# A change to a kernel

A Trainium2 kernel in raw Bass. Each change is traced through the code before it is run; then its result is given, and at the end why.

## The inputs

From the reference program:

~~~python
D_MODEL = 1024
BATCH = 1
SEQ = 512
DEPTH = 2
D_MIX = D_MODEL
CA = D_MIX // 2
A_GROUPS = 8
CONV_WIDTH = 31
CB = D_MIX // 2
GB = 4
DB = CB // GB
CHUNK = 128
N_HEADS = 16
HEAD_DIM = D_MIX // N_HEADS
Q_BLOCK = 128
D_FF = 2816
N_EVEN = (DEPTH + 1) // 2
N_ODD = DEPTH // 2
EPS = 1e-6
kernel_name = "hybrid_conv_gmlp_stickbreaking_macaron"
_drawn_inputs = setup_inputs
def setup_inputs(seed: int = 0) -> dict:
    key = jax.random.key(seed)
    ks = iter(jax.random.split(key, 32))
    f32 = jnp.float32
    def nrm(shape, fan_in):
        return jax.random.normal(next(ks), shape, f32) * (fan_in ** -0.5)
    def gain(shape):
        return 1.0 + 0.02 * jax.random.normal(next(ks), shape, f32)
    def bias(shape, s=0.02):
        return s * jax.random.normal(next(ks), shape, f32)
    return {
        "x": jax.random.normal(next(ks), (BATCH, SEQ, D_MODEL), f32),
        "g_ffn1": gain((DEPTH, D_MODEL)),
        "w_ffn1_gate": nrm((DEPTH, D_MODEL, D_FF), D_MODEL),
        "w_ffn1_up": nrm((DEPTH, D_MODEL, D_FF), D_MODEL),
        "w_ffn1_down": nrm((DEPTH, D_FF, D_MODEL), D_FF),
        "g_mix": gain((DEPTH, D_MODEL)),
        "w_in_ab": nrm((N_EVEN, D_MODEL, 2 * CA + 2 * CB), D_MODEL),
        "conv_w": nrm((N_EVEN, CONV_WIDTH, CA), CONV_WIDTH),
        "conv_b": bias((N_EVEN, CA)),
        "ln_a_g": gain((N_EVEN, CA)),
        "ln_a_b": bias((N_EVEN, CA)),
        "ln_v_g": gain((N_EVEN, GB, DB)),
        "ln_v_b": bias((N_EVEN, GB, DB)),
        "sp_w": nrm((N_EVEN, GB, CHUNK, CHUNK), CHUNK),
        "sp_b": 1.0 + bias((N_EVEN, GB, CHUNK), 0.1),
        "w_out_ab": nrm((N_EVEN, CA + CB, D_MODEL), CA + CB),
        "w_qkv": nrm((N_ODD, D_MODEL, 3 * D_MIX), D_MODEL),
        "w_o": nrm((N_ODD, D_MIX, D_MODEL), D_MIX),
        "g_ffn2": gain((DEPTH, D_MODEL)),
        "w_ffn2_gate": nrm((DEPTH, D_MODEL, D_FF), D_MODEL),
        "w_ffn2_up": nrm((DEPTH, D_MODEL, D_FF), D_MODEL),
        "w_ffn2_down": nrm((DEPTH, D_FF, D_MODEL), D_FF),
        "g_final": gain((D_MODEL,)),
    }
def setup_inputs(seed=0):
    import zlib
    import numpy as np
    out = dict(_drawn_inputs(seed))
    spreads = {}
    factors = {'g_ffn1': 4.817,
     'g_mix': 2.753,
     'conv_b': 3.974,
     'ln_a_g': 7.214,
     'ln_a_b': 7.502,
     'ln_v_g': 7.275,
     'ln_v_b': 7.749,
     'g_ffn2': 6.987,
     'g_final': 2.824}
    for name, (base, spread) in spreads.items():
        noise = np.random.default_rng([zlib.crc32(name.encode()), seed]).standard_normal(out[name].shape)
        drawn = base * np.exp(spread * noise) if base else spread * noise
        out[name] = __import__('jax').numpy.asarray(drawn.astype(out[name].dtype))
    for name, factor in factors.items():
        out[name] = (out[name] * factor).astype(out[name].dtype)
    return out
~~~

## The kernel

This version passes the check below. Parts that the changes do not touch are left out, as marked.

~~~python
from contextlib import ExitStack
import concourse.bass as bass
from concourse import mybir
F32 = mybir.dt.float32
F32R = mybir.dt.float32r
ALU = mybir.AluOpType
ACT = mybir.ActivationFunctionType
AX = mybir.AxisListType
P = 128
S = 512
D = 1024
DT = D // P
# ... lines 13 to 16 left out
CA = 512
CT = CA // P
TAPS = 31
PAD = TAPS - 1
GB = 4
# ... lines 22 to 27 left out
HF = FT // 2
# ... lines 29 to 41 left out
RING = 4
GROUP = 4
TAIL = 2
RING_AT = [1, 2, 3, 0]
DOWN_AT = [(r + 3) % RING for r in RING_AT]
# ... lines 47 to 53 left out
NORM_CONV, NORM_ATT, NORM_FINAL = 1, 4, 6
Q1B, Q1A, Q2A, Q2B = range(4)
PAIRS = [(0, 2), (2, 3), (3, 4)]
PARTS = 2 * len(PAIRS) + 2
SQUARED = {NORM_CONV: 0, NORM_ATT: 1, NORM_FINAL: 2}
GAIN_ROW = [0, 2 * DT, 4 * DT, DT, 3 * DT, 5 * DT, 6 * DT]
ROW_LN_G, ROW_LN_B, ROW_CONV_B = 7 * DT, 7 * DT + CT, 7 * DT + 2 * CT
# ... lines 61 to 68 stand in the diff
FIN = [(0, 0, 4), (0, 1, 5), (0, 2, 6), (0, 3, 7), (1, 0, 1), (1, 1, 2), (1, 2, 3), (1, 3, 4)]
EXP_LN_SET = 6
def trunk_kernel(nc, x, g_ffn1, w_ffn1_gate, w_ffn1_up, w_ffn1_down, g_mix, w_in_ab, conv_w, conv_b,
                 ln_a_g, ln_a_b, ln_v_g, ln_v_b, sp_w, sp_b, w_out_ab, w_qkv, w_o, g_ffn2,
                 w_ffn2_gate, w_ffn2_up, w_ffn2_down, g_final, out):
    ctx = ExitStack()
    with ctx:
        def sb(name, shape, dt=F32, scope=ctx):
            return scope.enter_context(nc.sbuf_tensor(name, shape, dt))
        def sem(name):
            return ctx.enter_context(nc.semaphore(name))
# ... lines 80 to 92 left out
        ident = sb("ident", [P, P])
        params = sb("params", [P, PARAM_ROWS])
        taps = sb("taps", [P, TAPS * CT])
        eps_col = sb("eps_col", [P, 1])
        eps_root = sb("eps_root", [P, 1])
        ps = ctx.enter_context(nc.psum_tensor("ps", [P, 8, 512], F32))
# ... lines 99 to 102 left out
        with ExitStack() as ffn_scope:
# ... lines 104 to 106 left out
            chain = sb("chain", [P, 2, 1024], scope=ffn_scope)
            x_sums = sb("x_sums", [P, 2, KH, HS], scope=ffn_scope)
            hid = sb("hid", [P, FT, S], scope=ffn_scope)
        with ExitStack() as evict_scope:
            copies = sb("copies", [P, 4, 2, HS], scope=evict_scope)
            act_in = sb("act_in", [P, 2, 2, S], scope=evict_scope)
        mixer_scope = ExitStack()
        xg_hi = sb("xg_hi", [P, DT, S], F32R, mixer_scope)
        xg_lo = sb("xg_lo", [P, DT, S], F32R, mixer_scope)
        with ExitStack() as conv_scope:
            a_pad = sb("a_pad", [P, CT, PAD + S], scope=conv_scope)
            y = sb("y", [P, CT, S], scope=conv_scope)
            v_mean = sb("v_mean", [P, TT, GB], scope=conv_scope)
            v_stat = sb("v_stat", [P, TT, GB], scope=conv_scope)
            v_rstd = sb("v_rstd", [P, TT, GB], scope=conv_scope)
            rinv2 = sb("rinv2", [P, TT], scope=conv_scope)
            g_buf = sb("g_buf", [P, 2, S], scope=conv_scope)
            sp_rows = sb("sp_rows", [P, GB, P], scope=conv_scope)
            sp_hi = sb("sp_hi", [P, GB, P], F32R, conv_scope)
            sp_lo = sb("sp_lo", [P, GB, P], F32R, conv_scope)
            sp_bias = sb("sp_bias", [P, GB, P], scope=conv_scope)
# ... lines 128 to 145 stand in the diff
            qk_f = sb("qk_f", [P, S], scope=att_scope)
            qk_hi = sb("qk_hi", [P, 2, 2, S], F32R, att_scope)
            qk_lo = sb("qk_lo", [P, 2, 2, S], F32R, att_scope)
            prob = sb("prob", [P, SCORES], scope=att_scope)
            prob_hi = sb("prob_hi", [P, SCORES], F32R, att_scope)
            prob_lo = sb("prob_lo", [P, SCORES], F32R, att_scope)
            keep = sb("keep", [P, SCORES], scope=att_scope)
            keep_hi = sb("keep_hi", [P, SCORES], F32R, att_scope)
            keep_lo = sb("keep_lo", [P, SCORES], F32R, att_scope)
            o_att = sb("o_att", [P, DT, S], scope=att_scope)
# ... lines 156 to 158 left out
        with ExitStack() as end:
            out_tok = sb("out_tok", [P, TT, D], scope=end)
# ... lines 161 to 213 left out
        dve_step = sem("dve_step")
        act_step = sem("act_step")
        a_gate_scaled = sem("a_gate_scaled")
        a_val_scaled = sem("a_val_scaled")
        a_sigmoid = sem("a_sigmoid")
# ... lines 219 to 229 stand in the diff
        v_squared = sem("v_squared")
        v_stat_made = sem("v_stat_made")
        v_std_made = sem("v_std_made")
        v_rstd_made = sem("v_rstd_made")
        sp_summed = sem("sp_summed")
# ... lines 235 to 237 left out
        sp_ready = sem("sp_ready")
        u_scaled = sem("u_scaled")
        mixed = sem("mixed")
        b_made = sem("b_made")
        b_hi_made = sem("b_hi_made")
        b_lo_made = sem("b_lo_made")
        conv_made = sem("conv_made")
        y_mean_sum = sem("y_mean_sum")
# ... lines 246 to 304 left out
        class Step:
# ... lines 306 to 314 left out
            def first(self):
                return self.i is None and self.f == 0
            def bank(self, n):
# ... lines 318 to 331 left out
        def three(pe, to, a_hi, a_lo, b_hi, b_lo, start, stop=False):
            pe.matmul(to, a_hi, b_hi, start=start, stop=False, skip_group_check=True)
            pe.matmul(to, a_hi, b_lo, start=False, stop=False, skip_group_check=True)
            return pe.matmul(to, a_lo, b_hi, start=False, stop=stop, skip_group_check=True)
# ... lines 336 to 343 left out
        def _(sp):
# ... lines 345 to 361 left out
            def load_chain(n, step, first=W11):
                sp.dma_start(step.chain().rearrange("p (k f) -> p k f", k=KH),
                             gate_block(n, first, step)).then_inc(chain_loaded[step.f % 2], 16)
# ... lines 365 to 438 left out
            for n in range(4):
                k0 = CT if n < 2 else 0
# ... lines 441 to 450 left out
            for n in range(4):
                k0 = 4 * (n // 2)
# ... lines 453 to 461 left out
        def _(pe):
# ... lines 463 to 500 left out
            def gate_item(n, step, item):
# ... lines 502 to 511 left out
                gate_pass(n, item, step.bank(n), range(KH), 2).then_inc(item_used, 1)
            def first_part(n, item, ks, made):
                bank = Step(0).bank(n)
# ... lines 515 to 551 left out
            def down_item(n, e, at):
                part, slot = PART_S2 + e % 2, (DOWN_AT[n] + e) % RING
# ... lines 554 to 563 left out
            def ffn(n):
# ... lines 565 to 570 left out
                for e in range(FT - TAIL):
# ... lines 572 to 576 left out
                    first = GROUP * (e // HF)
# ... lines 578 to 622 left out
            pe.transpose(ps[:, GROUP, 0:PARAM_ROWS], param_rows[:, :], ident[0:PARAM_ROWS, 0:PARAM_ROWS])
            pe.transpose(ps[:, GROUP, P:P + TAPS * CT], conv_rows[:, :], ident[0:TAPS * CT, 0:TAPS * CT]).then_inc(turned, 1)
# ... lines 625 to 627 left out
            for i in range(CT):
                pe.wait_ge(w_lo_made, c0 + i + 1)
                if i >= 2:
                    pe.wait_ge(a_val_scaled, i - 1)
                s = i % 2
                first = i == 0
                pair_chunk(slot_of(c0 + i), (2 * s, 2 * s + 1), NORM_CONV if first else None, first,
                           NORM_CONV if first else None)
            pe.wait_ge(mixer_params, 16 * 2)
            pe.wait_ge(a_val_scaled, 3)
            for g in range(GB):
                mm = pe.transpose(ps[:, 0, g * P:(g + 1) * P], sp_rows[:, g, :], ident[:, :])
            mm.then_inc(turned, 1)
            pe.wait_ge(rms_made, NORM_CONV + 1)
# ... lines 642 to 664 stand in the diff
                if i == 1:
                    pe.wait_ge(sp_shift_made, 1)
                pair_chunk(slot_of(c0 + 6 + i), (2 * i, 2 * i + 1))
            pe.wait_ge(v_centred, TT)
            for g in range(GB):
                for t in range(TT):
                    pe.wait_ge(v_n_lo_made, t + 1)
                    mm = three(pe, ps[:, 4 + g, t * P:(t + 1) * P], v_n_hi[:, t, g * P:(g + 1) * P],
# ... lines 673 to 697 stand in the diff
                    elif n == 1 and m == 3:
                        pe.wait_ge(y_std_made, 1)
                    for k in range(4):
                        if n < 2:
                            pe.wait_ge(b_lo_made, k + 1)
                            hi_part, lo_part = b_hi[:, k, :], b_lo[:, k, :]
# ... lines 704 to 706 left out
                        mm = three(pe, ps[:, j, :], *tile(slot_of(c0 + 8 + n), 4 * k + m), hi_part, lo_part,
# ... lines 708 to 778 left out
            def out_tile(q, bank, k_from=0, k_to=4):
                n, k0 = q // 4, 4 * (q // 8)
                pe.wait_ge(w_lo_made, c0 + 13 + n)
                for k in range(k_from, k_to):
                    pe.wait_ge(o_lo_made, k0 + k + 1)
# ... lines 784 to 843 left out
        def _(act):
            steps = [0]
            def step(ins):
                steps[0] += 1
                ins.then_inc(act_step, 1)
                act.wait_ge(act_step, steps[0])
            def split_static(c):
                act.wait_ge(w_loaded[c % 2], 32 * (c // 2 + 1))
                if c == 0:
                    act.wait_ge(item_used, USED0[1])
                elif c == C_ATT:
                    act.wait_ge(item_used, USED0[3])
                elif c == 1:
                    act.wait_ge(down_summed, DT)
                elif c == C_ATT + 1:
                    act.wait_ge(down_summed, 3 * DT)
                else:
                    act.wait_ge(w_used, c - 1)
                slot = slot_of(c)
                act.activation(w_hi_c[:, slot, :], stage_c[:, slot, :], ACT.Copy).then_inc(w_hi_made, 1)
            def x_tile(n, j, ready):
                act.wait_ge(x_ready, ready)
                act.activation(xg_hi[:, bass.ds(j, 1), :].rearrange("p a s -> p (a s)"),
                               x_res[:, bass.ds(j, 1), :].rearrange("p a s -> p (a s)"), ACT.Copy,
                               scale=params[:, bass.ds(j + GAIN_ROW[n], 1)]).then_inc(xg_hi_made, 1)
            def token_rms(n, bank=6):
                act.wait_ge(ssq_summed, n + 1)
                act.activation(rms[:, :], ps[:, bank, :], ACT.Sqrt, bias=eps_col[:, 0:1], scale=1.0 / D).then_inc(rms_made, 1)
            def token_rms_tok(n, bank=7):
                act.wait_ge(tok_summed, n)
                act.activation(tok_rms[:, :], ps[:, bank, 0:TT], ACT.Sqrt, bias=eps_col[:, 0:1],
                               scale=1.0 / D).then_inc(tok_rms_made, 1)
# ... lines 876 to 893 left out
            def hi(n, step, item):
# ... lines 895 to 923 left out
            def copy_v(n, step):
# ... lines 925 to 927 left out
                act.activation(copies[:, 3].rearrange("p g c -> p (g c)"), ps[:, step.bank(n), :], ACT.Copy).then_inc(v_copied, 1)
# ... lines 929 to 969 left out
            def row_hi(n, e):
# ... lines 971 to 975 left out
                act.activation(w_hi[:, (DOWN_AT[n] + e) % RING, :], stage[:, e % RING, :], ACT.Copy).then_inc(item_hi_made, 1)
            def hid_hi(n, e):
# ... lines 978 to 984 left out
                act.activation(xs_hi[:, PART_S2 + e % 2].rearrange("p k c -> p (k c)"),
                               hid[:, 2 * pair:2 * pair + 2, :].rearrange("p a s -> p (a s)"), ACT.Copy).then_inc(hid_hi_made, 1)
# ... lines 987 to 1040 left out
            def x_plain(n, group):
                k0, k1 = PAIRS[group]
                for k in range(k0, k1):
# ... lines 1044 to 1055 left out
                    act.activation(x_gain[:, k, Q2A:Q2B + 1, :], x2.rearrange("p (h c) -> p h c", h=2), ACT.Copy,
                                   scale=g2).then_inc(x_scaled, 1)
                act.wait_ge(x_scaled, KH * n + k1)
                act.activation(xs_hi[:, X1A:X2B + 1, k0:k1, :], x_gain[:, k0:k1, Q1A:Q2B + 1, :].rearrange("p k q c -> p q k c"),
                               ACT.Copy).then_inc(xs_hi_made, 1)
            def x_diffs(n, group):
                k0, k1 = PAIRS[group]
                act.wait_ge(x_sums_made, PARTS * n + 2 * group + 2)
                act.activation(xs_hi[:, PART_S3:PART_S1 + 1, k0:k1, :], x_sums[:, :, k0:k1, :], ACT.Copy).then_inc(xs_hi_made, 1)
            def x_rest(n):
# ... lines 1066 to 1068 left out
                act.activation(xs_hi[:, PART_S2].rearrange("p k c -> p (k c)"), x_sums[:, 1].rearrange("p k c -> p (k c)"),
                               ACT.Copy).then_inc(xs_hi_made, 1)
# ... lines 1071 to 1073 left out
                act.activation(xs_hi[:, PART_S4].rearrange("p k c -> p (k c)"), x_sums[:, 0].rearrange("p k c -> p (k c)"),
                               ACT.Copy).then_inc(xs_hi_made, 1)
# ... lines 1076 to 1100 left out
            def final_tile(j, ready):
                act.wait_ge(ssq_added, ready)
                act.activation(x_res[:, bass.ds(j, 1), :].rearrange("p a s -> p (a s)"),
                               x_res[:, bass.ds(j, 1), :].rearrange("p a s -> p (a s)"), ACT.Copy,
                               scale=params[:, bass.ds(j + GAIN_ROW[NORM_FINAL], 1)]).then_inc(y_fin_made, 1)
# ... lines 1106 to 1109 left out
            act.wait_ge(turned, DT + 1)
            x_early(0)
            x_late(0)
            ffn(0)
            c0 = C_CONV
# ... lines 1115 to 1124 stand in the diff
            sigmoid(0)
            split_static(c0 + 2)
# ... lines 1127 to 1151 stand in the diff
                for g in range(GB):
# ... lines 1153 to 1160 stand in the diff
                    ins = act.activation(v_cen[:, t, g, :], v_cen[:, t, g, :], ACT.Copy, scale=v_rstd[:, t, g:g + 1])
                ins.then_inc(v_scaled, 1)
# ... lines 1163 to 1173 stand in the diff
                act.activation(v_cen[:, i].rearrange("p g c -> p (g c)"), y[:, i, :], ACT.Square).then_inc(y_squared, 1)
            act.wait_ge(y_var_sum, 1)
            act.activation(rms[:, :], ps[:, 7, :], ACT.Sqrt, bias=eps_col[:, 0:1], scale=1.0 / CA).then_inc(y_std_made, 1)
            for i in range(CT):
                act.wait_ge(y_normed, i + 1)
                act.activation(y[:, i, :], y[:, i, :], ACT.Silu, scale=params[:, ROW_LN_G + i:ROW_LN_G + i + 1],
                               bias=params[:, ROW_LN_B + i:ROW_LN_B + i + 1]).then_inc(a_silu, 1)
                act.wait_ge(a_silu, i + 1)
                act.activation(a_hi[:, i, :], y[:, i, :], ACT.Copy).then_inc(a_hi_made, 1)
            split_static(c0 + 11)
# ... lines 1184 to 1188 left out
            split_static(c0 + 1)
            token_rms(NORM_ATT)
            token_rms_tok(2)
            def split_v(half):
                act.wait_ge(tok_rinv_made, 2)
                act.wait_ge(w_used, c0 + 3 + 2 * half)
                for t in range(TT):
                    act.activation(v_hi[:, t, half * 512:(half + 1) * 512], ps[:, 4 - 4 * half + t, :], ACT.Copy,
                                   scale=tok_rinv[:, t:t + 1]).then_inc(v_hi_made, 1)
            def split_proj(n):
                act.wait_ge(proj_scaled, n + 1)
                act.activation(qk_hi[:, (n // 2) % 2, n % 2, :], qk_f[:, :], ACT.Copy).then_inc(proj_hi_made, 1)
# ... lines 1201 to 1203 left out
            def split_out(j):
                act.wait_ge(o_copied, 2 * j + 2)
                act.activation(v_hi[:, :, j * P:(j + 1) * P], o_att[:, j, :].rearrange("p (t c) -> p t c", t=TT),
                               ACT.Copy).then_inc(o_hi_made, 1)
# ... lines 1208 to 1217 left out
            for h in range(HEADS + 2):
                if h < HEADS:
# ... lines 1220 to 1224 left out
                    act.activation(keep[:, :], keep[:, :], ACT.Ln, bias=1.0).then_inc(log1p_made, 1)
# ... lines 1226 to 1232 left out
                if h >= 2:
                    act.wait_ge(att_summed, h - 1)
                    r = slice(DH * (h % 2), DH * (h % 2) + DH)
                    act.activation(o_att[r, (h - 2) // 2, :], ps[r, 7, :], ACT.Copy).then_inc(o_copied, 1)
# ... lines 1237 to 1248 left out
            for n in range(1, len(FIN), 2):
                half, t, bank = FIN[n]
                act.wait_ge(fin_turned, n + 1)
                act.activation(out_tok[:, t, half * 512:(half + 1) * 512], ps[:, bank, :], ACT.Copy,
                               scale=tok_rinv[:, t:t + 1]).then_inc(fin_odd, 1)
        @block.vector
        def _(dve):
            steps = [0]
            def step(ins):
                steps[0] += 1
                ins.then_inc(dve_step, 1)
                dve.wait_ge(dve_step, steps[0])
                return ins
            def split_static(c):
                slot = slot_of(c)
                dve.wait_ge(w_hi_made, c + 1)
                dve.tensor_tensor(w_lo_c[:, slot, :], stage_c[:, slot, :], w_hi_c[:, slot, :].bitcast(F32),
                                  ALU.subtract).then_inc(w_lo_made, 1)
            def x_low(n, j, made):
                dve.wait_ge(xg_hi_made, made)
                dve.scalar_tensor_tensor(xg_lo[:, bass.ds(j, 1), :].rearrange("p a s -> p (a s)"),
# ... lines 1270 to 1272 left out
                                         ALU.mult, ALU.subtract).then_inc(xg_lo_made, 1)
            def add_to_x(j, bank, factor, done):
                xj = x_res[:, bass.ds(j, 1), :].rearrange("p a s -> p (a s)")
                dve.scalar_tensor_tensor(xj, ps[:, bank, :], factor, xj, ALU.mult, ALU.add).then_inc(done, 1)
# ... lines 1277 to 1291 left out
            def s57(n, step):
# ... lines 1293 to 1296 left out
                dve.tensor_tensor(copies[:, 2], copies[:, 1], half(step.bank(n) + 3), ALU.subtract).then_inc(evicted, 1)
            def c11(n, step):
# ... lines 1299 to 1302 left out
                dve.tensor_tensor(act_in[:, 1, :, 0:HS], half(step.bank(n) + 1), copies[:, 0], ALU.add).then_inc(evicted, 1)
            def c22(n, step):
                dve.wait_ge(evicted, step.count(EVICTS, n * HF * EVICTS + 1))
                dve.wait_ge(v_copied, step.count(1, n * HF + 1))
                dve.tensor_tensor(act_in[:, 0, :, HS:S], copies[:, 2], half(step.bank(n)), ALU.subtract).then_inc(evicted, 1)
            def c12(n, step):
                dve.wait_ge(item_used, step.count(ITEMS, USED0[n] + W22 + 1))
                dve.tensor_tensor(act_in[:, 0, :, 0:HS], half(step.bank(n) + 2), copies[:, 3], ALU.subtract).then_inc(evicted, 1)
            def c21(n, step):
                dve.wait_ge(item_used, step.count(ITEMS, USED0[n] + T4 + 1))
                dve.tensor_tensor(act_in[:, 1, :, HS:S], half(step.bank(n) + 3), copies[:, 3], ALU.add).then_inc(evicted, 1)
            def scale_gate(n, step):
                dve.wait_ge(evicted, step.count(EVICTS, n * HF * EVICTS + 4))
                dve.tensor_tensor(act_in[:, 0], act_in[:, 0], rinv[:, :].unsqueeze(1).to_broadcast([P, 2, S]),
                                  ALU.mult).then_inc(gate_scaled, 1)
            def make_hid(n, step):
                dve.wait_ge(silu_made, step.count(1, n * HF + 1))
                dve.wait_ge(evicted, step.count(EVICTS, (n * HF + 1) * EVICTS))
                dve.tensor_tensor(hid[:, bass.ds(step.count(2, 0), 2), :], act_in[:, 0], act_in[:, 1], ALU.mult).then_inc(hid_made, 1)
# ... lines 1322 to 1374 left out
            def scale_hid(n, pair):
                dve.wait_ge(hid_made, n * HF + pair + 1)
                dve.tensor_tensor(hid[:, 2 * pair:2 * pair + 2, :], hid[:, 2 * pair:2 * pair + 2, :],
                                  rinv[:, :].unsqueeze(1).to_broadcast([P, 2, S]), ALU.mult).then_inc(hid_scaled, 1)
# ... lines 1379 to 1381 left out
            def hid_lo(n, e):
                pair, part = e % HF, PART_S2 + e % 2
# ... lines 1384 to 1386 left out
                dve.tensor_tensor(xs_lo[:, part].rearrange("p k c -> p (k c)"),
                                  hid[:, 2 * pair:2 * pair + 2, :].rearrange("p a s -> p (a s)"),
                                  xs_hi[:, part].rearrange("p k c -> p (k c)").bitcast(F32), ALU.subtract).then_inc(hid_lo_made, 1)
# ... lines 1390 to 1414 left out
            def x_sum(n, group):
                k0, k1 = PAIRS[group]
# ... lines 1417 to 1423 left out
            def x_plain_low(n, group):
                k0, k1 = PAIRS[group]
                dve.wait_ge(xs_hi_made, PARTS * n + 2 * group + 1)
                dve.tensor_tensor(xs_lo[:, X1A:X2B + 1, k0:k1, :], x_gain[:, k0:k1, Q1A:Q2B + 1, :].rearrange("p k q c -> p q k c"),
                                  xs_hi[:, X1A:X2B + 1, k0:k1, :].bitcast(F32), ALU.subtract).then_inc(xs_lo_made, 1)
            def x_diffs_low(n, group):
                k0, k1 = PAIRS[group]
                dve.wait_ge(xs_hi_made, PARTS * n + 2 * group + 2)
                dve.wait_ge(x_sums_made, PARTS * n + 2 * group + 2)
                dve.tensor_tensor(xs_lo[:, PART_S3:PART_S1 + 1, k0:k1, :], x_sums[:, :, k0:k1, :],
                                  xs_hi[:, PART_S3:PART_S1 + 1, k0:k1, :].bitcast(F32), ALU.subtract).then_inc(xs_lo_made, 1)
# ... lines 1435 to 1438 left out
            def x_rest(n):
# ... lines 1440 to 1443 left out
                dve.tensor_tensor(x_sums[:, 0], x_sums[:, 1], x_gain[:, :, Q2A, :], ALU.add).then_inc(x_sums_made, 1)
# ... lines 1445 to 1498 left out
            for j in range(GROUP):
                x_copy(j)
                if j == 1:
                    dve.wait_ge(turned, DT + 1)
                    dve.tensor_copy(params[:, :], ps[:, GROUP, 0:PARAM_ROWS])
                    dve.tensor_copy(taps[:, :], ps[:, GROUP, P:P + TAPS * CT]).then_inc(turned_out, 1)
# ... lines 1505 to 1507 left out
            x_group(0, 1)
            lo(0, Step(0), T3)
            lo(0, Step(0), W21)
            x_group(0, 2)
# ... lines 1512 to 1518 stand in the diff
                    i = min((i for i in tiles if taken[i] < TAPS), key=lambda i: taken[i])
                    k = taken[i]
                    seen, yi = a_pad[:, i, k:k + S], y[:, i, :]
                    w = taps[:, k * CT + i:k * CT + i + 1]
                    if k:
                        dve.wait_ge(dve_step, last[i])
                        ins = dve.scalar_tensor_tensor(yi, seen, w, yi, ALU.mult, ALU.add)
                    else:
                        ins = dve.tensor_scalar(yi, seen, w, params[:, ROW_CONV_B + i:ROW_CONV_B + i + 1],
                                                ALU.mult, ALU.add)
                    taken[i] += 1
                    if taken[i] == TAPS:
                        ins.then_inc(conv_made, 1)
                    else:
                        steps[0] += 1
                        last[i] = steps[0]
                        ins.then_inc(dve_step, 1)
            def gate_pair(i):
                dve.wait_ge(w_used, c0 + i + 1)
                dve.tensor_tensor(g_buf[:, 0, :], ps[:, 2 * (i % 2) + 1, :], rinv[:, :], ALU.mult).then_inc(a_gate_scaled, 1)
# ... lines 1539 to 1549 stand in the diff
            step(dve.memset(a_pad[:, :, 0:PAD], 0.0))
            invert_rms(NORM_CONV)
            invert_rms_tok(1)
            step(dve.tensor_tensor(rinv2[:, :], tok_rinv[:, :], tok_rinv[:, :], ALU.mult))
            gate_pair(0)
            split_static(c0 + 2)
            convolve(TAPS_AT[0], 0)
            gate_pair(1)
            split_static(c0 + 3)
# ... lines 1559 to 1576 stand in the diff
                step(dve.tensor_reduce(v_mean[:, t, :], sums_v, AX.X, ALU.add))
                dve.scalar_tensor_tensor(v_cen[:, t], v_mean[:, t, :].unsqueeze(2).to_broadcast([P, GB, P]), -1.0 / P,
                                         sums_v, ALU.mult, ALU.add).then_inc(v_centred, 1)
            split_static(c0 + 7)
            dve.wait_ge(sp_summed, 1)
            dve.wait_ge(mixer_params, 16 * 2)
            for g in range(GB):
                ins = dve.scalar_tensor_tensor(sp_shift[:, g, :], ps[:, 2, g * P:(g + 1) * P],
                                               params[:, ROW_LNV_B + g:ROW_LNV_B + g + 1], sp_bias[:, g, :], ALU.mult, ALU.add)
            ins.then_inc(sp_shift_made, 1)
# ... lines 1587 to 1593 stand in the diff
                              ALU.mult).then_inc(v_rstd_made, 1)
# ... lines 1595 to 1603 stand in the diff
            split_static(c0 + 8)
# ... lines 1605 to 1610 stand in the diff
                dve.wait_ge(b_hi_made, g + 1)
                dve.tensor_tensor(b_lo[:, g, :], u[:, g, :], b_hi[:, g, :].bitcast(F32), ALU.subtract).then_inc(b_lo_made, 1)
            for g in range(GB):
                dve.wait_ge(mixed, g + 1)
                step(dve.scalar_tensor_tensor(v_cen[:, g].rearrange("p g c -> p (g c)").rearrange("p (t c) -> p t c", t=TT),
                                              ps[:, 4 + g, :].rearrange("p (t c) -> p t c", t=TT),
                                              params[:, ROW_LNV_G + g:ROW_LNV_G + g + 1],
                                              sp_shift[:, g, :].unsqueeze(1).to_broadcast([P, TT, P]), ALU.mult, ALU.add))
                dve.tensor_tensor(u[:, g, :], u[:, g, :], v_cen[:, g].rearrange("p g c -> p (g c)"),
                                  ALU.mult).then_inc(b_made, 1)
                if g:
# ... lines 1622 to 1631 stand in the diff
                dve.scalar_tensor_tensor(y[:, i, :], ps[:, 7, :], -1.0 / CA, y[:, i, :], ALU.mult,
                                         ALU.add).then_inc(y_centred, 1)
            split_static(c0 + 10)
            dve.wait_ge(y_std_made, 1)
            step(dve.reciprocal(g_buf[:, 1, :], rms[:, :]))
            for i in range(CT):
                dve.wait_ge(y_squared, CT)
                dve.tensor_tensor(y[:, i, :], y[:, i, :], g_buf[:, 1, :], ALU.mult).then_inc(y_normed, 1)
            for i in range(CT):
                dve.wait_ge(a_hi_made, i + 1)
                dve.tensor_tensor(a_lo[:, i, :], y[:, i, :], a_hi[:, i, :].bitcast(F32), ALU.subtract).then_inc(a_lo_made, 1)
            split_static(c0 + 11)
# ... lines 1644 to 1675 left out
            def scale_proj(n):
# ... lines 1677 to 1682 left out
                dve.scalar_tensor_tensor(qk_f[:, :], ps[:, 2 + n if n < 2 else 6, :], 1.0 if n % 2 else DH ** -0.5, rinv[:, :],
                                         ALU.mult, ALU.mult).then_inc(proj_scaled, 1)
# ... lines 1685 to 1712 left out
            for h in range(HEADS + 2):
# ... lines 1714 to 1721 left out
                if h < HEADS:
                    dve.wait_ge(log1p_made, h + 1)
                    dve.scalar_tensor_tensor(keep[:, :], zall(h), 0.0, keep[:, :], ALU.max, ALU.add).then_inc(keep_made, 1)
# ... lines 1725 to 1772 left out
            for n in range(0, len(FIN), 2):
                half, t, bank = FIN[n]
                dve.wait_ge(fin_turned, n + 1)
                dve.tensor_scalar(out_tok[:, t, half * 512:(half + 1) * 512], ps[:, bank, :],
                                  tok_rinv[:, t:t + 1], None, ALU.mult).then_inc(fin_even, 1)
        @block.gpsimd
        def _(pool):
            steps = [0]
            def step(ins):
                steps[0] += 1
                ins.then_inc(pool_step, 1)
                pool.wait_ge(pool_step, steps[0])
# ... lines 1785 to 1793 left out
            def square_tile(norm, j):
                pool.wait_ge(x_ready, norm * DT + j + 1)
                pool.tensor_tensor(sq[:, :], x_res[:, j, :], x_res[:, j, :], ALU.mult).then_inc(sq_made, 1)
                pool.wait_ge(sq_made, SQUARED[norm] * DT + j + 1)
                pool.tensor_tensor(ssq[:, :], ssq[:, :], sq[:, :], ALU.add).then_inc(ssq_added, 1)
                pool.wait_ge(ssq_added, squares_ready(norm, j))
            def add_t1(n, step):
                pool.wait_ge(chain_loaded[step.f % 2], step.chain_count(n))
                if n == 0 and step.f == 0:
                    pool.wait_ge(raw_loaded[RAW_OF[W11]], 16)
                    pool.tensor_tensor(step.chain(), step.chain(), raw(step, W11), ALU.add).then_inc(t1_first_made, 1)
                    return
                pool.dma_start(step.chain().rearrange("p (k f) -> p k f", k=KH), gate_block(n, T3, step),
                               accum_op=ALU.add).then_inc(t1_made, 16)
            def add_t3(n, step):
                pool.wait_ge(raw_loaded[RAW_OF[T3]], step.count(16, raw_count(n, RAW_OF[T3]) + 16))
                pool.dma_start(raw(step, T3).rearrange("p (k f) -> p k f", k=KH), gate_block(n, W22, step),
                               accum_op=ALU.add).then_inc(t3_made, 16)
            def add_t2(n, step):
                pool.wait_ge(item_lo_made, step.count(ITEMS, n * FFN_ITEMS + T1 + 1))
                pool.wait_ge(raw_loaded[RAW_OF[W22]], step.count(16, raw_count(n, RAW_OF[W22]) + 16))
                pool.tensor_tensor(step.chain(), step.chain(), raw(step, W22), ALU.add).then_inc(t2_made, 1)
            def add_t4(n, step):
                pool.wait_ge(item_lo_made, step.count(ITEMS, n * FFN_ITEMS + T2 + 1))
                pool.wait_ge(raw_loaded[RAW_OF[W21]], step.count(16, raw_count(n, RAW_OF[W21]) + 16))
                pool.tensor_tensor(step.chain(), step.chain(), raw(step, W21), ALU.add).then_inc(t4_made, 1)
            def fold_squares(n):
                pool.wait_ge(x_squared, DT * (n + 1))
                pool.dma_start(hid[:, 0:GROUP, :], hid[:, GROUP:DT, :], accum_op=ALU.add).then_inc(squares_folded, 16)
            def add_first(n):
# ... lines 1824 to 1826 left out
                pool.dma_start(Step(0).chain().rearrange("p (k f) -> p k f", k=KH), gate_block(n, W22, Step(0)),
                               accum_op=ALU.add).then_inc(t2_first_made, 16)
# ... lines 1829 to 1849 left out
            def mask_diagonals(of, compare, count_sem):
                for b in range(TT):
                    at = KEY_OFF[b]
                    ins = pool.affine_select(out=of[:, at:at + P], in_=of[:, at:at + P], compare_op=compare, fill=0.0,
                                             base=0, pattern=[[1, P]], channel_multiplier=-1)
                ins.then_inc(count_sem, 1)
            step(pool.memset(ident[:, :], 0.0))
            pool.affine_select(out=ident[:, :], in_=ident[:, :], compare_op=ALU.not_equal, fill=1.0, base=0,
                               pattern=[[-1, P]], channel_multiplier=1).then_inc(consts_made, 1)
            load_params(pool, param_vectors[4:], 7 * DT, biases_loaded)
            pool.dma_start(conv_rows[:, :], conv_w[0].rearrange("k (c p) -> (k c) p", p=P)).then_inc(biases_loaded, 16)
            pool.memset(ones[:, :], 1.0)
            pool.memset(eps_col[:, :], EPS)
            step(pool.memset(neg_ones[:, :].bitcast(F32), -1.0))
            pool.affine_select(out=neg_tri[:, :], in_=neg_ones[:, :].bitcast(F32), compare_op=ALU.is_ge, fill=0.0, base=0,
# ... lines 1865 to 1870 stand in the diff
                                         pattern=[[1, P]], channel_multiplier=-1)
# ... lines 1872 to 1877 stand in the diff
            for h in range(HEADS + 1):
                if h < HEADS:
                    pool.wait_ge(keep_made, h + 1)
                    mask_diagonals(keep, ALU.is_gt, keep_masked)
# ... lines 1882 to 1889 left out
_OUT = ((1, S, D), "float32")
def kernel(**inputs):
# ... lines 1892 to 1901 left out
    shape, dtype = _OUT
# ... lines 1903 to 1906 left out
~~~

## The check

Each version is built for the chip and then run in the instruction-level simulator with its race detector on. The run must end, and the outputs must be finite and agree with the reference within bounds. A version can fail by a data race, a semaphore race, a deadlock, NaN or inf, wrong values, a read of memory that it has not written, or a refusal by the build. The simulator fills memory that was never written with NaN and refuses most reads of bytes that still belong to an earlier tile. The race detector takes semaphore waits and drains, with what follows from them, as order. Queue order serves between TensorE's matmuls and transposes, except in the row-tile case below; on another engine it does not order a compute instruction's write after an earlier compute instruction's read, whatever the distance. It also counts as data races, when nothing orders them, two engines on one PSUM bank and 32-partition quadrant, reads included; two matmuls from different row tiles of one tiling mode into one bank and quadrant; and two Pool instructions in which different Q7 cores both read or both write the same 16 partitions, the cores being counted from each operand's start partition. A wait on an engine's compute instruction covers its earlier compute instructions. Most reads of SBUF or PSUM bytes last written under another tensor's name are refused, padding included.

## Change 1, to the kernel above

~~~diff
--- before.py
+++ after.py
@@ -61,8 +61,12 @@
 ROW_LNV_G, ROW_LNV_B = 7 * DT + 3 * CT, 7 * DT + 3 * CT + GB
 PARAM_ROWS = 7 * DT + 3 * CT + 2 * GB
 PE_TILE = CT - 1
-EARLY = 16
-TAPS_AT = [10, 10, 8, 26, 11, 3, 2, 1]
+POOL_TILE = 1
+PE_TAPS = 17
+PROD_RING = 8
+POOL_SUMS = [(POOL_TILE, k) for k in range(1, TAPS)] + [(PE_TILE, k) for k in range(PE_TAPS + 1, TAPS)]
+SUMS_AHEAD = 18
+TAPS_AT = [10, 8, 6, 8, 8, 2, 6, 2]
 KEY_COLS = [S - P * b for b in range(TT)]
 KEY_OFF = [0, 512, 1024, 896]
 SCORES = 1280
@@ -128,18 +132,16 @@
             sp_shift = sb("sp_shift", [P, GB, P], scope=conv_scope)
             taps_hi = sb("taps_hi", [P, TAPS], F32R, conv_scope)
             taps_lo = sb("taps_lo", [P, TAPS], F32R, conv_scope)
-            with ExitStack() as early_scope:
-                diags_early = [sb(f"diags_early_{part}", [P, EARLY, P], F32R, early_scope) for part in ("hi", "lo")]
+            prods = sb("prods", [P, PROD_RING, S], scope=conv_scope)
             u = sb("u", [P, GB, S], scope=conv_scope)
             v_cen = sb("v_cen", [P, TT, GB, P], scope=conv_scope)
             v_n_hi = sb("v_n_hi", [P, TT, S], F32R, conv_scope)
             v_n_lo = sb("v_n_lo", [P, TT, S], F32R, conv_scope)
-            b_hi = sb("b_hi", [P, GB, S], F32R, conv_scope)
-            b_lo = sb("b_lo", [P, GB, S], F32R, conv_scope)
+            b_hi, b_lo = xg_hi[:, 0:GB, :], xg_hi[:, GB:2 * GB, :]
             with ExitStack() as late_scope:
                 a_pad_hi = sb("a_pad_hi", [P, PAD + S], F32R, late_scope)
                 a_pad_lo = sb("a_pad_lo", [P, PAD + S], F32R, late_scope)
-                diags_late = [sb(f"diags_late_{part}", [P, TAPS - EARLY, P], F32R, late_scope) for part in ("hi", "lo")]
+                diags = [sb(f"diags_{part}", [P, PE_TAPS, P], F32R, late_scope) for part in ("hi", "lo")]
             a_hi = sb("a_hi", [P, CT, S], F32R, conv_scope)
             a_lo = sb("a_lo", [P, CT, S], F32R, conv_scope)
         with ExitStack() as att_scope:
@@ -219,11 +221,13 @@
         taps_hi_made = sem("taps_hi_made")
         taps_lo_made = sem("taps_lo_made")
         diags_made = sem("diags_made")
-        a_made = sem("a_made")
+        a_pad_made = sem("a_pad_made")
         a_pad_hi_made = sem("a_pad_hi_made")
         a_pad_lo_made = sem("a_pad_lo_made")
         taps_summed = sem("taps_summed")
-        taps_copied = sem("taps_copied")
+        prods_made = sem("prods_made")
+        prods_added = sem("prods_added")
+        firsts_made = sem("firsts_made")
         late_added = sem("late_added")
         v_scaled = sem("v_scaled")
         v_centred = sem("v_centred")
@@ -642,23 +646,12 @@
             pe.wait_ge(tok_rms_made, 1)
             pe.wait_ge(w_lo_made, c0 + 5)
             v_chunk(slot_of(c0 + 4), 0, 4, False).then_inc(w_used, 1)
-            def convolve_diagonal(bank, diags, first):
-                taps = diags[0].shape[1]
-                for n in range(taps):
-                    k = first + n
-                    mm = three(pe, ps[:, bank, :], diags[0][:, n, :], diags[1][:, n, :], a_pad_hi[:, k:k + S],
-                               a_pad_lo[:, k:k + S], start=(n == 0), stop=(n == taps - 1))
-                mm.then_inc(taps_summed, 1)
-            pe.wait_ge(diags_made, 2)
-            pe.wait_ge(a_pad_lo_made, 1)
-            convolve_diagonal(1, diags_early, 0)
             pe.wait_ge(w_lo_made, c0 + 6)
             v_chunk(slot_of(c0 + 5), 4, 4, True).then_inc(w_used, 1)
             pe.wait_ge(sp_ready, 1)
             pe.matmul(ps[:, 2, :], ones[:, :], sp_rows[:, :, :].rearrange("p g t -> p (g t)"), start=True,
                       stop=True).then_inc(sp_summed, 1)
             pe.wait_ge(a_val_scaled, CT)
-            pe.wait_ge(taps_copied, 1)
             pe.wait_ge(turned_out, 2)
             for i in range(2):
                 pe.wait_ge(w_lo_made, c0 + 7 + i)
@@ -673,25 +666,34 @@
                                v_n_lo[:, t, g * P:(g + 1) * P], sp_hi[:, g, :], sp_lo[:, g, :], start=True, stop=True)
                 mm.then_inc(mixed, 1)
             pe.wait_ge(u_scaled, GB)
-            pe.wait_ge(diags_made, 4)
-            convolve_diagonal(3, diags_late, EARLY)
+            pe.wait_ge(diags_made, 3)
+            pe.wait_ge(a_pad_lo_made, 1)
+            for k in range(PE_TAPS):
+                mm = three(pe, ps[:, 3, :], diags[0][:, k, :], diags[1][:, k, :], a_pad_hi[:, k:k + S],
+                           a_pad_lo[:, k:k + S], start=(k == 0), stop=(k == PE_TAPS - 1))
+            mm.then_inc(taps_summed, 1)
             def sum_rows(tile_of, made):
-                for n, i in enumerate((PE_TILE, 0, 1, 2)):
+                for n, i in enumerate((POOL_TILE, 0, 2, PE_TILE)):
                     made(n)
                     mm = pe.matmul(ps[:, 7, :], ones[:, :], tile_of(i), start=(n == 0), stop=(n == CT - 1))
                 return mm
+            def conv_ready(n):
+                if n == 0:
+                    pe.wait_ge(prods_added, TAPS - 1)
+                elif n < CT - 1:
+                    pe.wait_ge(conv_made, n)
+                else:
+                    pe.wait_ge(late_added, 1)
             for n in range(4):
                 pe.wait_ge(w_lo_made, c0 + 9 + n)
                 for m in range(4):
                     j = 4 * (n % 2) + m
                     if n == 0 and m < 3:
                         pe.wait_ge(u_scaled, m + 1)
-                    elif n == 0:
-                        pe.wait_ge(late_added, 1)
+                    if n == 0 and m == 2:
+                        pe.wait_ge(b_made, GB)
+                        sum_rows(lambda i: y[:, i, :], conv_ready).then_inc(y_mean_sum, 1)
                     elif n == 1 and m == 0:
-                        pe.wait_ge(b_made, GB)
-                        sum_rows(lambda i: y[:, i, :], lambda k: pe.wait_ge(conv_made, k) if k else pe.wait_ge(late_added, 1)).then_inc(y_mean_sum, 1)
-                    elif n == 1 and m == 2:
                         pe.wait_ge(y_centred, CT)
                         sum_rows(lambda i: v_cen[:, i].rearrange("p g c -> p (g c)"),
                                  lambda k: pe.wait_ge(y_squared, CT)).then_inc(y_var_sum, 1)
@@ -1115,10 +1117,22 @@
             def sigmoid(i):
                 act.wait_ge(a_gate_scaled, i + 1)
                 act.activation(g_buf[:, 0, :], g_buf[:, 0, :], ACT.Sigmoid).then_inc(a_sigmoid, 1)
-            def diagonals(diag, part, k0, first, last):
+            def diagonals(diag, part, first, last):
                 for k in range(first, last):
-                    ins = act.activation(diag[:, k, :], ident[:, :], ACT.Copy, scale=part[:, k0 + k:k0 + k + 1].bitcast(F32))
-                return ins
+                    ins = act.activation(diag[:, k, :], ident[:, :], ACT.Copy, scale=part[:, k:k + 1].bitcast(F32))
+                ins.then_inc(diags_made, 1)
+            def tap_of(i, k):
+                return taps[:, k * CT + i:k * CT + i + 1]
+            def first_product(i, k):
+                act.activation(y[:, i, :], a_pad[:, i, k:k + S], ACT.Identity, scale=tap_of(i, k),
+                               bias=params[:, ROW_CONV_B + i:ROW_CONV_B + i + 1]).then_inc(firsts_made, 1)
+            def products(first, last):
+                for m in range(first, last):
+                    i, k = POOL_SUMS[m]
+                    if m >= PROD_RING:
+                        act.wait_ge(prods_added, m - PROD_RING + 1)
+                    act.activation(prods[:, m % PROD_RING, :], a_pad[:, i, k:k + S], ACT.Copy,
+                                   scale=tap_of(i, k)).then_inc(prods_made, 1)
             split_static(c0 + 1)
             token_rms(NORM_CONV)
             token_rms_tok(1)
@@ -1127,25 +1141,29 @@
             sigmoid(1)
             act.activation(taps_hi[:, :], taps[:, PE_TILE:TAPS * CT:CT], ACT.Copy).then_inc(taps_hi_made, 1)
             split_static(c0 + 3)
+            act.wait_ge(a_pad_made, POOL_TILE + 1)
+            first_product(POOL_TILE, 0)
+            products(0, 7)
+            split_static(c0 + 4)
+            products(7, 9)
+            sigmoid(2)
+            products(9, 13)
             act.wait_ge(taps_hi_made, 1)
-            diagonals(diags_early[0], taps_hi, 0, 0, EARLY).then_inc(diags_made, 1)
-            split_static(c0 + 4)
             act.wait_ge(taps_lo_made, 1)
-            diagonals(diags_early[1], taps_lo, 0, 0, EARLY // 2)
-            sigmoid(2)
-            diagonals(diags_early[1], taps_lo, 0, EARLY // 2, EARLY).then_inc(diags_made, 1)
-            sigmoid(3)
-            act.wait_ge(a_made, 1)
-            act.activation(a_pad_hi[:, :], a_pad[:, PE_TILE, :], ACT.Copy).then_inc(a_pad_hi_made, 1)
+            diagonals(diags[1], taps_lo, 0, PE_TAPS // 2)
             split_static(c0 + 5)
             act.wait_ge(turned, DT + 2)
             act.activation(sp_rows[:, :, :], ps[:, 0, :].rearrange("p (g t) -> p g t", g=GB), ACT.Copy).then_inc(turned_out, 1)
-            diagonals(diags_late[0], taps_hi, EARLY, 0, TAPS - EARLY).then_inc(diags_made, 1)
-            diagonals(diags_late[1], taps_lo, EARLY, 0, TAPS - EARLY).then_inc(diags_made, 1)
+            products(13, 17)
+            sigmoid(3)
+            products(17, 19)
+            act.wait_ge(a_pad_made, PE_TILE + 1)
+            act.activation(a_pad_hi[:, :], a_pad[:, PE_TILE, :], ACT.Copy).then_inc(a_pad_hi_made, 1)
+            products(19, 21)
             split_static(c0 + 6)
-            act.wait_ge(taps_summed, 1)
-            act.activation(y[:, PE_TILE, :], ps[:, 1, :], ACT.Identity,
-                           bias=params[:, ROW_CONV_B + PE_TILE:ROW_CONV_B + PE_TILE + 1]).then_inc(taps_copied, 1)
+            products(21, 25)
+            diagonals(diags[0], taps_hi, 0, PE_TAPS)
+            diagonals(diags[1], taps_lo, PE_TAPS // 2, PE_TAPS)
             split_static(c0 + 7)
             for t in range(TT):
                 act.wait_ge(v_centred, t + 1)
@@ -1153,8 +1171,10 @@
                     ins = act.activation(u[:, t, g * P:(g + 1) * P], v_cen[:, t, g, :], ACT.Square,
                                          accum_out=v_stat[:, t, g:g + 1])
                 ins.then_inc(v_squared, 1)
+            products(25, 27)
             act.wait_ge(v_stat_made, 1)
             act.activation(v_stat[:, :, :], v_stat[:, :, :], ACT.Sqrt, bias=eps_col[:, 0:1], scale=1.0 / P).then_inc(v_std_made, 1)
+            products(27, 30)
             act.wait_ge(v_rstd_made, 1)
             for t in range(TT):
                 for g in range(GB):
@@ -1163,11 +1183,16 @@
             for t in range(TT):
                 act.wait_ge(v_scaled, t + 1)
                 act.activation(v_n_hi[:, t, :], v_cen[:, t].rearrange("p g c -> p (g c)"), ACT.Copy).then_inc(v_n_hi_made, 1)
+            first_product(PE_TILE, PE_TAPS)
+            products(30, 36)
             split_static(c0 + 8)
             split_static(c0 + 9)
+            products(36, 38)
             for g in range(GB):
                 act.wait_ge(b_made, g + 1)
                 act.activation(b_hi[:, g, :], u[:, g, :], ACT.Copy).then_inc(b_hi_made, 1)
+                if g == 1:
+                    products(38, len(POOL_SUMS))
             split_static(c0 + 10)
             for i in range(CT):
                 act.wait_ge(y_centred, i + 1)
@@ -1512,7 +1537,7 @@
             x_rest(0)
             ffn(0)
             c0 = C_CONV
-            taken = [0] * (CT - 1)
+            taken = [0] * CT
             last = [0] * CT
             def convolve(n, *tiles):
                 for _ in range(n):
@@ -1539,11 +1564,8 @@
                 dve.tensor_tensor(g_buf[:, 1, :], ps[:, 2 * (i % 2), :], rinv[:, :], ALU.mult).then_inc(a_val_scaled, 1)
                 dve.wait_ge(a_val_scaled, i + 1)
                 dve.wait_ge(a_sigmoid, i + 1)
-                ins = dve.tensor_tensor(a_pad[:, i, PAD:PAD + S], g_buf[:, 0, :], g_buf[:, 1, :], ALU.mult)
-                if i == PE_TILE:
-                    ins.then_inc(a_made, 1)
-                else:
-                    step(ins)
+                dve.tensor_tensor(a_pad[:, i, PAD:PAD + S], g_buf[:, 0, :], g_buf[:, 1, :], ALU.mult).then_inc(a_pad_made, 1)
+                dve.wait_ge(a_pad_made, i + 1)
             def scale_u(g):
                 dve.tensor_tensor(u[:, g, :], ps[:, g, :], rinv[:, :], ALU.mult).then_inc(u_scaled, 1)
             split_static(c0 + 1)
@@ -1559,18 +1581,18 @@
             dve.wait_ge(taps_hi_made, 1)
             dve.tensor_tensor(taps_lo[:, :], taps[:, PE_TILE:TAPS * CT:CT], taps_hi[:, :].bitcast(F32),
                               ALU.subtract).then_inc(taps_lo_made, 1)
-            convolve(TAPS_AT[1], 0, 1)
+            convolve(TAPS_AT[1], 0)
             gate_pair(2)
             split_static(c0 + 4)
-            convolve(TAPS_AT[2], 0, 1, 2)
+            convolve(TAPS_AT[2], 0, 2)
+            split_static(c0 + 5)
             gate_pair(3)
+            convolve(TAPS_AT[3], 0, 2)
+            split_static(c0 + 6)
             dve.wait_ge(a_pad_hi_made, 1)
             dve.tensor_tensor(a_pad_lo[:, :], a_pad[:, PE_TILE, :], a_pad_hi[:, :].bitcast(F32),
                               ALU.subtract).then_inc(a_pad_lo_made, 1)
-            split_static(c0 + 5)
-            convolve(TAPS_AT[3], 0, 1, 2)
-            split_static(c0 + 6)
-            convolve(TAPS_AT[4], 0, 1, 2)
+            convolve(TAPS_AT[4], 0, 2)
             dve.wait_ge(w_used, c0 + 6)
             for t in range(TT):
                 sums_v = ps[:, 4 + t, :].rearrange("p (g c) -> p g c", g=GB)
@@ -1587,7 +1609,7 @@
             dve.wait_ge(v_squared, TT)
             dve.tensor_tensor(v_stat[:, :, :], v_stat[:, :, :], rinv2[:, :].unsqueeze(2).to_broadcast([P, TT, GB]),
                               ALU.mult).then_inc(v_stat_made, 1)
-            convolve(TAPS_AT[5], 0, 1, 2)
+            convolve(TAPS_AT[5], 0, 2)
             dve.wait_ge(v_std_made, 1)
             step(dve.reciprocal(v_rstd[:, :, :], v_stat[:, :, :]))
             dve.tensor_tensor(v_rstd[:, :, :], v_rstd[:, :, :], tok_rinv[:, :].unsqueeze(2).to_broadcast([P, TT, GB]),
@@ -1595,9 +1617,8 @@
             dve.wait_ge(w_used, c0 + 7)
             scale_u(0)
             scale_u(1)
-            convolve(TAPS_AT[6], 0, 1, 2)
+            convolve(TAPS_AT[6], 0, 2)
             for t in range(TT):
-                convolve(TAPS_AT[7], 0, 1, 2)
                 dve.wait_ge(v_n_hi_made, t + 1)
                 dve.tensor_tensor(v_n_lo[:, t, :], v_cen[:, t].rearrange("p g c -> p (g c)"),
                                   v_n_hi[:, t, :].bitcast(F32), ALU.subtract).then_inc(v_n_lo_made, 1)
@@ -1605,6 +1626,7 @@
             dve.wait_ge(w_used, c0 + 8)
             scale_u(2)
             scale_u(3)
+            convolve(TAPS_AT[7], 0, 2)
             dve.wait_ge(u_scaled, GB)
             dve.wait_ge(sp_shift_made, 1)
             def b_low(g):
@@ -1622,10 +1644,10 @@
                     b_low(g - 1)
             b_low(GB - 1)
             split_static(c0 + 9)
-            dve.wait_ge(taps_summed, 2)
-            dve.wait_ge(taps_copied, 1)
+            convolve(2 * TAPS - sum(taken), 0, 2)
+            dve.wait_ge(taps_summed, 1)
+            dve.wait_ge(prods_added, len(POOL_SUMS))
             dve.tensor_tensor(y[:, PE_TILE, :], ps[:, 3, :], y[:, PE_TILE, :], ALU.add).then_inc(late_added, 1)
-            convolve(TAPS * PE_TILE - sum(taken), 0, 1, 2)
             dve.wait_ge(y_mean_sum, 1)
             dve.wait_ge(late_added, 1)
             for i in range(CT):
@@ -1865,6 +1887,17 @@
                                pattern=[[-1, P]], channel_multiplier=1).then_inc(consts_made, 1)
             add_first(0)
             ffn(0)
+            def add_products(first, last):
+                for m in range(first, last):
+                    i, k = POOL_SUMS[m]
+                    if k == POOL_SUMS[0][1]:
+                        pool.wait_ge(firsts_made, 1)
+                    elif m == TAPS - 1:
+                        pool.wait_ge(firsts_made, 2)
+                    pool.wait_ge(prods_made, m + 1)
+                    pool.tensor_tensor(y[:, i, :], y[:, i, :], prods[:, m % PROD_RING, :], ALU.add).then_inc(prods_added, 1)
+                    pool.wait_ge(prods_added, m + 1)
+            add_products(0, SUMS_AHEAD)
             pool.wait_ge(turned_out, 2)
             for g in range(GB):
                 ins = pool.affine_select(out=sp_rows[:, g, :], in_=sp_rows[:, g, :], compare_op=ALU.is_ge, fill=0.0, base=0,
@@ -1872,6 +1905,7 @@
             step(ins)
             step(pool.tensor_copy(sp_hi[:, :, :], sp_rows[:, :, :]))
             pool.tensor_tensor(sp_lo[:, :, :], sp_rows[:, :, :], sp_hi[:, :, :].bitcast(F32), ALU.subtract).then_inc(sp_ready, 1)
+            add_products(SUMS_AHEAD, len(POOL_SUMS))
             add_first(1)
             ffn(1)
             ffn(2)
~~~

### Trace

1. Hunks in order.
- Constants: `EARLY` goes. `POOL_TILE=1`, `PE_TAPS=17`, `PROD_RING=8`, `POOL_SUMS` (30+13=43 pairs), `SUMS_AHEAD=18` and a new `TAPS_AT` arrive.
- SBUF: `diags_early` and the separate `b_hi`/`b_lo` go. `prods` [P,8,512] arrives, `b_hi`/`b_lo` become halves of `xg_hi`, and `diags` holds 17 taps.
- Semaphores: `a_made` becomes `a_pad_made`. `prods_made`, `prods_added` and `firsts_made` replace `taps_copied`.
- PE, first hunk: the early convolution into bank 1 goes, with its waits on `diags_made` 2, `a_pad_lo_made` 1 and `taps_copied` 1.
- PE, second hunk: one 17-tap convolution into bank 3; the sum rows are reordered and moved to n=0, m=2.
- ACT: first products, products and diagonals are interleaved with the splits and sigmoids.
- DVE: tiles 0 and 2 only; `gate_pair` increments `a_pad_made`; `split_static(c0 + 5)` moves ahead of `gate_pair(3)`.
- Pool: `add_products(0, 18)` before the `sp_rows` work, `add_products(18, 43)` after it.

2. Tap arithmetic. Tile 1: `first_product(POOL_TILE, 0)` gives tap 0 with bias, and the sums give taps 1..30. Tile 3: PE gives taps 0..16, `first_product(PE_TILE, PE_TAPS)` gives tap 17 with bias, and the sums give 18..30. Both reach 31. `TAPS_AT` sums to 50 and the closing convolve does 62-50=12. Tile 0 has 18 taps before tile 2 starts. Tile 2 gets 6, then 8 (14), then draws level at 18 within the batch of 8. From there ties go to tile 0, so tile 0 reaches 31 first. `conv_made` 1 and 2 therefore stand for tiles 0 and 2, as `POOL_TILE, 0, 2, PE_TILE` needs.

3. Does the ring hold? For m=8, ACT waits `prods_added` 1, so slot 0 has been read. For m=26 it waits 19. For m=42 it waits 35. Pool waits `prods_made` m+1 before reading, and waits `prods_added` m+1 before the next add to the same `y` tile. For m=0, k==1 waits `firsts_made` 1; m==30 waits 2; no second-list k equals 1. The ring is ordered. All operands are in SBUF, which Pool may reach.

4. Can the ring stall? Pool's first 18 adds need m=17, issued after `sigmoid(3)`. That needs DVE's `gate_pair(3)`, which follows `split_static(c0 + 5)`, and ACT's split of c0+5 is earlier in its queue. The `sp_rows` copy by ACT (`turned_out` 2) also precedes. m=26 needs add 18, which Pool makes after `sp_ready`; nothing there waits on ACT's later work. At the end, `products(38, ...)` follows b_hi for g=1, and DVE's wait on `b_hi_made` 3 comes later while Pool drains freely. No cycle appears in the printed lines.

5. Do `b_hi`/`b_lo` overwrite an `xg_hi` still in use? ACT writes b_hi after `b_made`, which follows `mixed`. The `mixed` matmuls come after both `pair_chunk` calls of c0+6 and c0+7, the last printed PE uses of the mixer's input. b_lo waits `b_hi_made` too. The tensor name stays `xg_hi`, so no foreign-name read arises.

6. Removed PE waits, listed against what follows. `taps_copied` guarded bank 1, which no longer holds a convolution. `diags_made` reappears as 3: three calls of `diagonals` give 3. `a_pad_lo_made` reappears before the new convolution. But its old position also preceded the `sp_summed` matmul: `pe.matmul(ps[:, 2, :], ones[:, :], sp_rows...)`. Who last used bank 2?

7. `pair_chunk` i=3 has s=1 and banks (2,3). `gate_pair(3)` on DVE reads bank 3 with `.then_inc(a_gate_scaled, 1)`, then bank 2 through `ps[:, 2 * (i % 2), :]` with `.then_inc(a_val_scaled, 1)`, the fourth increment. PE's `pe.wait_ge(a_val_scaled, CT)` stands after the `sp_summed` matmul, so it does not cover it. Before the change, `a_pad_lo_made` 1 came from DVE after `gate_pair(3)`, and so did w_lo of c0+5.

8. Does any other wait cover it now? PE's earlier `pe.wait_ge(a_val_scaled, 3)` covers i=2 only. `pe.wait_ge(w_lo_made, c0 + 6)` is met by DVE's `split_static(c0 + 5)`, now issued before `gate_pair(3)`. That leaves `pe.wait_ge(sp_ready, 1)`.

9. Following `sp_ready` back: Pool does 18 adds, the last waiting `prods_made` 18, then `turned_out` 2. Product 17 is in ACT's `products(17, 19)`, straight after `sigmoid(3)`, which waits `a_gate_scaled` 4. That is the read of bank 3, the instruction before the bank 2 read. ACT's `act.wait_ge(a_pad_made, PE_TILE + 1)`, which would imply the second read, comes after `products(17, 19)`. Product 18 is not needed by the first 18 adds. `turned_out` 2 depends on PE's transposes, after `a_val_scaled` 3 only. So no printed chain reaches `a_val_scaled` 4. The completion of one DVE instruction says nothing about the next.

10. The pair is DVE reading bank 2 on all partitions and PE writing the same bank and bytes, with nothing between them. The Trainium skill's PSUM page says that a bank must be guarded by semaphore per bank and quadrant, since the hardware does not arbitrate. In time DVE would usually be well ahead, through the sigmoid, a product and an add, but that is no order. The body of `v_chunk` is left out; its printed calls name banks 4 to 7, and nothing printed shows a wait on `a_val_scaled` in it.

11. Remaining places. Bank 3: the new convolution follows `u_scaled` GB, and `late_added` is waited for in the sum rows before m=3 writes bank 3. Bank 7: the sums follow `b_made` GB, after DVE's read of mixed g=3; the variance sum follows `y_centred` CT; j=7 follows `y_std_made`. a_hi/a_lo over the diagonals: `taps_summed`, `late_added` and `y_normed` order them. SBUF: prods 16384 + four 8192 buffers 32768 + late 4336+17408 = 70896 bytes, against 49152+19696 = 68848, a growth of 2 KiB.

12. Forecast: the one fault found is the unordered pair on PSUM bank 2, `gate_pair(3)`'s value read against the `sp_summed` matmul. Values would most likely be right, but the race detector counts only semaphore order, so the version is expected to fail as a data race.

Verdict before the run: it fails with a data race (chance of passing: 8 in 100).

### Result

The version failed with a data race.

~~~text
PsumBankConflict: PSUM bank conflict (core 0): PE WRITE(ps) and the earlier DVE READ(ps) both use PSUM bank 2, partitions 0-31, and nothing orders them: the earlier instruction is DVE instruction #298 and engine PE is only synchronized with DVE instructions through #297.
Prior Instruction I-12675 : DVE TensorTensor out=[dt.float32@g_buf_set+512:[[1024, 128], [1, 512]]] in=[dt.float32@ps_set+1024:[[4096, 128], [1, 512]], dt.float32@rinv_set:[[512, 128], [1, 512]]] op=AluOpType.mult  update:S[a_val_scaled]++1
Current Instruction I-2823 :  PE Matmult wait:S[sp_ready]>=1 out=[dt.float32@ps_set+1024:[[4096, 128], [1, 512]]] in=[dt.float32@sp_rows_set:[[512, 128], [1, 512]], dt.float32@ones_set:[[128, 128], [1, 128]]] start_tensor_calc=True stop_tensor_calc=True tile_size=(128, 128) tile_position=(0, 0)  update:S[sp_summed]++1
~~~

## Trying a fix

Steps 7 to 10 found this fault. DVE instruction #298 is the value read in `gate_pair(3)` on bank 2; I-2823 is the `sp_summed` matmul. Its wait on `sp_ready` orders DVE only through #297, the gate read. `a_val_scaled` at `CT` must be waited for before that matmul.

~~~diff
--- before.py
+++ after.py
@@ -650,7 +650,7 @@
             v_chunk(slot_of(c0 + 5), 4, 4, True).then_inc(w_used, 1)
             pe.wait_ge(sp_ready, 1)
+            pe.wait_ge(a_val_scaled, CT)
             pe.matmul(ps[:, 2, :], ones[:, :], sp_rows[:, :, :].rearrange("p g t -> p (g t)"), start=True,
                       stop=True).then_inc(sp_summed, 1)
-            pe.wait_ge(a_val_scaled, CT)
             pe.wait_ge(turned_out, 2)
             for i in range(2):
~~~

The moved wait covers DVE #298 and still precedes both later `pair_chunk` calls, so banks 0 to 3 stay guarded. It adds no cycle: `gate_pair(3)` needs only earlier PE chunks and `sigmoid(3)` follows its gate read. Counts and space are unchanged. The remaining risk is a second fault behind this one, in the shifted buffers, the `xg_hi` halves or left-out lines. Chance of passing: 83 in 100.

The patched version passed the check.

The pass confirms the missing order and that no second fault stood behind it in the simulator; the patched version was not run on a chip. The patch cures the fault and gives up only the matmul's freedom to start before `gate_pair(3)`'s value read. The forecast's "needs only earlier PE chunks" is too narrow: `gate_pair(3)` also stands behind `split_static(c0 + 5)`, which waits for ACT's `w_hi_made` at c0+6.

## Why change 1 failed

Two engines' accesses to one PSUM bank and quadrant must be ordered, by the check text and the Trainium skill's PSUM page. Before the change, `a_pad_lo_made` 1 and `w_lo_made` c0+6 each covered the read. If the two overlapped on a chip, it would raise `PSUM_COLLISION`, and the read would mostly return wrong data. Whether they would overlap in time is not run.

The trace in hindsight. The forecast of the trace was right. Steps 7 to 9 decided it, and they hold.

Step 10 rests on the left-out body of `v_chunk`: its calls print only arguments such as `0, 4` and `4, 4`, so banks 4 to 7 are inferred, supported by DVE's `ps[:, 4 + t, :]`. The message settles the doubt whether that body hides a covering wait. Step 12's "Values would most likely be right" is not run. Its "counts only semaphore order" is too narrow: the detector also takes drains and, between TensorE's matmuls and transposes, queue order, except for two from different row tiles of one tiling mode into one bank and quadrant; neither orders this pair. The pass of the patched version supports steps 3 to 5 and the orderings of step 11 in the simulator.

To carry over. When a PE block is moved and its waits go with it, or a DVE step is moved ahead of another, find for each later matmul into a reused PSUM bank an order, direct or through other waits, that reaches another engine's last access of that bank in the same quadrants, not only the instruction before it. A wait on a later compute instruction of that engine serves too.
